# A change to a kernel

A Trainium2 kernel in Tile. Each change is traced through the code before it is run; then its result is given, and at the end why.

## The inputs

From the reference program:

~~~python
D_MODEL = 1024
BATCH = 1
SEQ = 1024
DEPTH = 1
MIX_WIDTH = D_MODEL
POOL_WIDTH = MIX_WIDTH // 2
POOL_WINDOWS = (2, 4, 8, 16)
N_POOL_GROUPS = len(POOL_WINDOWS)
POOL_GROUP = POOL_WIDTH // N_POOL_GROUPS
NA_WIDTH = MIX_WIDTH - POOL_WIDTH
NA_HEAD_DIM = 64
NA_HEADS = NA_WIDTH // NA_HEAD_DIM
GRID_W = 64
WIN_ROWS = 8
WIN_COLS = 16
COL_BLOCK = 16
COL_BAND = 2 * WIN_COLS
N_COL_BLOCKS = GRID_W // COL_BLOCK
D_FF = 4 * D_MODEL
IN_WIDTH = POOL_WIDTH + 3 * NA_WIDTH
EPS = 1e-6
kernel_name = "hybrid_pool_neighbourhood_attn_block"
_drawn_inputs = setup_inputs
def setup_inputs(seed: int = 0) -> dict:
    key = jax.random.key(seed)
    ks = jax.random.split(key, 12)
    f32 = jnp.float32
    x = jax.random.normal(ks[0], (BATCH, SEQ, D_MODEL), f32)
    norm_mix_g = 1.0 + 0.02 * jax.random.normal(ks[1], (DEPTH, D_MODEL), f32)
    w_in = jax.random.normal(ks[2], (DEPTH, D_MODEL, IN_WIDTH), f32) * D_MODEL ** -0.5
    w_pool = jax.random.normal(ks[3], (DEPTH, N_POOL_GROUPS, POOL_GROUP, POOL_GROUP), f32) * POOL_GROUP ** -0.5
    pool_scale = 1.0 + 0.1 * jax.random.normal(ks[4], (DEPTH, POOL_WIDTH), f32)
    rpb = 0.5 * jax.random.normal(ks[5], (DEPTH, NA_HEADS, 2 * WIN_ROWS - 1, 2 * WIN_COLS - 1), f32)
    w_out = jax.random.normal(ks[6], (DEPTH, MIX_WIDTH, D_MODEL), f32) * MIX_WIDTH ** -0.5
    norm_mlp_g = 1.0 + 0.02 * jax.random.normal(ks[7], (DEPTH, D_MODEL), f32)
    w_up = jax.random.normal(ks[8], (DEPTH, D_MODEL, D_FF), f32) * D_MODEL ** -0.5
    w_down = jax.random.normal(ks[9], (DEPTH, D_FF, D_MODEL), f32) * D_FF ** -0.5
    final_g = 1.0 + 0.02 * jax.random.normal(ks[10], (D_MODEL,), f32)
    return {"x": x, "norm_mix_g": norm_mix_g, "w_in": w_in, "w_pool": w_pool,
            "pool_scale": pool_scale, "rpb": rpb, "w_out": w_out,
            "norm_mlp_g": norm_mlp_g, "w_up": w_up, "w_down": w_down,
            "final_g": final_g}
def setup_inputs(seed=0):
    import zlib
    import numpy as np
    out = dict(_drawn_inputs(seed))
    spreads = {}
    factors = {'norm_mix_g': 4.407, 'norm_mlp_g': 3.445, 'final_g': 2.916}
    for name, (base, spread) in spreads.items():
        noise = np.random.default_rng([zlib.crc32(name.encode()), seed]).standard_normal(out[name].shape)
        drawn = base * np.exp(spread * noise) if base else spread * noise
        out[name] = __import__('jax').numpy.asarray(drawn.astype(out[name].dtype))
    for name, factor in factors.items():
        out[name] = (out[name] * factor).astype(out[name].dtype)
    return out
~~~

## The kernel

This version passes the check below.

~~~python
from contextlib import ExitStack
import concourse.bass as bass
import concourse.tile as tile
from concourse import mybir
from concourse.masks import make_identity
from concourse._compat import with_exitstack
F32 = mybir.dt.float32
F32R = mybir.dt.float32r
AF = mybir.ActivationFunctionType
ALU = mybir.AluOpType
PSUM = bass.MemoryType.PSUM
DRAM = bass.MemoryType.DRAM
P = 128
T = 1024
D = 1024
DFF = 4096
NC8 = 8
HALF = 512
WINDOWS = (2, 4, 8, 16)
GW = 64
EPS = 1e-6
BIG = 1e30
BANDS = ((0, 24, 0), (8, 32, 1), (24, 32, 1), (40, 24, 2))
WIDTHS = (24, 32, 24)
WOFF = (0, 24, 56)
WSUM = 80
KR = 12
FBLK = 2
@with_exitstack
def block_kernel(ctx, tc, x, norm_mix_g, w_in, w_pool, pool_scale, rpb, w_out,
                 norm_mlp_g, w_up, w_down, final_g, out):
    nc = tc.nc
    x = x[0]
    w_in = w_in[0]
    w_pool = w_pool[0]
    rpb = rpb[0]
    w_out = w_out[0]
    w_up = w_up[0]
    w_down = w_down[0]
    out = out[0]
    const = ctx.enter_context(tc.tile_pool(name="const", bufs=1))
    dram = ctx.enter_context(tc.tile_pool(name="dram", bufs=1, space=DRAM))
    psum = ctx.enter_context(tc.tile_pool(name="psum", bufs=2, space=PSUM))
    small = ctx.enter_context(tc.tile_pool(name="small", bufs=4))
    k2 = ctx.enter_context(tc.tile_pool(name="k2", bufs=4))
    k4 = ctx.enter_context(tc.tile_pool(name="k4", bufs=16))
    k16 = ctx.enter_context(tc.tile_pool(name="k16", bufs=4))
    def bank(tag):
        return psum.tile([P, 512], F32, tag=tag, name=f"ps_{tag}")
    def t2(name, dt=F32):
        return k2.tile([P, 512], dt, tag="k2", name=name)
    def t4(name, dt=F32):
        return k4.tile([P, 1024], dt, tag="k4", name=name)
    def t4w(name):
        return k4.tile([P, 1040], F32, tag="k4", name=name)
    def t16(name):
        return k16.tile([P, 4096], F32R, tag="k16", name=name)
    def r32(ap):
        return ap.bitcast(F32)
    ident = const.tile([P, P], F32, name="ident")
    make_identity(nc, ident)
    mhalf = const.tile([P, 1], F32, name="mhalf")
    nc.gpsimd.memset(mhalf, -0.5)
    psc = const.tile([P, 4], F32, name="psc")
    ef = const.tile([P, 4, 16], F32, name="ef")
    for g, w in enumerate(WINDOWS):
        for t in range(w // 2):
            nc.gpsimd.memset(ef[:, g, t:t + 1], w / (t + w // 2))
        for i in range(w // 2 - 1):
            nc.gpsimd.memset(ef[:, g, 8 + i:9 + i], w / (w - 1 - i))
    def split(hi, lo, src, lo_eng=None):
        nc.scalar.copy(out=hi, in_=src)
        (lo_eng or nc.vector).tensor_tensor(out=lo, in0=src, in1=r32(hi), op=ALU.subtract)
    def rstd(ssq):
        ms = small.tile([P, 1], F32, tag="ms", name="ms")
        if len(ssq) == 2:
            nc.gpsimd.tensor_scalar(out=ms, in0=ssq[0], scalar1=ssq[1], scalar2=EPS,
                                    op0=ALU.add, op1=ALU.add)
        else:
            nc.gpsimd.tensor_scalar(out=ms, in0=ssq[0], scalar1=EPS, scalar2=None, op0=ALU.add)
        rs = small.tile([P, 1], F32, tag="rs", name="rs")
        nc.gpsimd.tensor_tensor(out=rs, in0=ms, in1=mhalf, op=ALU.pow)
        return rs
    def sumsq(src, scratch):
        ssq = small.tile([P, 1], F32, tag="ssq", name="ssq")
        nc.scalar.activation(out=scratch, in_=src, func=AF.Square, scale=D ** -0.5, accum_out=ssq)
        return ssq
    def normed(src, gs, hn):
        n = D // len(gs)
        cuts = [slice(k * n, (k + 1) * n) for k in range(len(gs))]
        rs = rstd([sumsq(src[:, c], hn[:, c]) for c in cuts])
        for c, g in zip(cuts, gs):
            nc.vector.scalar_tensor_tensor(out=hn[:, c], in0=src[:, c], scalar=rs, in1=g,
                                           op0=ALU.mult, op1=ALU.mult)
    def transposed(hn, hi, lo, t0, tags):
        for g in range(2):
            pt = bank(tags[g])
            for k in range(4):
                c = 4 * g + k
                nc.tensor.transpose(pt[:, k * P:(k + 1) * P], hn[:, c * P:(c + 1) * P], ident)
            split(hi[g][:, :, t0:t0 + P], lo[g][:, :, t0:t0 + P],
                  pt.rearrange("p (k t) -> p k t", k=4))
    def three(ps, wh, wl, ah, al, first, last):
        nc.tensor.matmul(ps, wh, ah, start=first, stop=False)
        yield
        nc.tensor.matmul(ps, wh, al, start=False, stop=False)
        yield
        nc.tensor.matmul(ps, wl, ah, start=False, stop=last)
        yield
    later = []
    def step(k):
        if later and k % 4 == 0:
            later.pop(0)()
    def flush():
        while later:
            later.pop(0)()
    def run(steps):
        for k, _ in enumerate(steps):
            step(k)
    def quads(ts):
        return [t.rearrange("p (c t) -> p c t", c=4) for t in ts]
    vd = dram.tile([T, HALF], F32, name="vd")
    ad = dram.tile([T, D], F32, name="ad")
    di = dram.tile([8, 5, 16, KR, WSUM], F32, name="di")
    df = dram.tile([8, 8, 16, 8, WSUM], F32, name="df")
    def pieces(hi, lo, src, n, eng=None):
        w = src.shape[1] // n
        for k in range(n):
            sl = slice(k * w, (k + 1) * w)
            later.append(lambda sl=sl: split(hi[:, sl], lo[:, sl], src[:, sl], lo_eng=eng))
    def fetch(col):
        raw = t4("wraw").rearrange("p (c n) -> p c n", c=NC8)
        nc.sync.dma_start(out=raw, in_=w_in[:, col:col + P].rearrange("(c p) n -> p c n", p=P))
        wh = t4("wh", F32R).rearrange("p (c n) -> p c n", c=NC8)
        wl = t4("wl", F32R).rearrange("p (c n) -> p c n", c=NC8)
        return wh, wl, raw
    hh = quads([t16("hh0"), t16("hh1")])
    hl = quads([t16("hl0"), t16("hl1")])
    with ExitStack() as pv:
        vp = pv.enter_context(tc.tile_pool(name="vp", bufs=1))
        hp_ = pv.enter_context(tc.tile_pool(name="hn", bufs=2))
        wvh = vp.tile([P, NC8, HALF], F32R, name="wvh")
        wvl = vp.tile([P, NC8, HALF], F32R, name="wvl")
        gb = vp.tile([P, D], F32, name="gb")
        ones = vp.tile([1, P], F32, name="ones")
        grow = vp.tile([1, D], F32, name="grow")
        xts, raws = [], []
        def load_x(tt, parts=1):
            xt = t4("xt")
            n = D // parts
            for k in range(parts):
                nc.sync.dma_start(out=xt[:, k * n:(k + 1) * n],
                                  in_=x[tt * P:(tt + 1) * P, k * n:(k + 1) * n])
            xts.append(xt)
        tb = pv.enter_context(tc.tile_pool(name="tb", bufs=1))
        p0 = tb.tile([8, 15, 72], F32, name="p0")
        strip = tb.tile([P, 15, 32], F32, name="strip")
        nc.gpsimd.memset(ones, 1.0)
        nc.gpsimd.memset(p0, 0.0)
        nc.scalar.dma_start(out=grow, in_=norm_mix_g)
        load_x(0, 2)
        for i in range(4):
            raw = t4("wvraw").rearrange("p (c n) -> p c n", c=2)
            nc.sync.dma_start(out=raw, in_=w_in[2 * i * P:2 * (i + 1) * P, 1536:2048]
                              .rearrange("(c p) n -> p c n", p=P))
            raws.append(raw)
            if i == 1:
                load_x(1)
        nc.sync.dma_start(out=p0[:, :, 32:63], in_=rpb)
        with nc.allow_non_contiguous_dma(reason="512 scales"):
            nc.sync.dma_start(out=psc, in_=pool_scale.rearrange("o (g p) -> p (o g)", p=P))
        for tt in range(2, NC8):
            load_x(tt)
        gps = [bank("O") for _ in range(2)]
        for nh, ps in enumerate(gps):
            nc.tensor.matmul(ps, ones, grow[:, nh * HALF:(nh + 1) * HALF], start=True, stop=True)
        def norm_x(tt):
            hn = hp_.tile([P, D], F32, tag="hn", name="hn")
            normed(xts[tt], gps if tt == 0 else [gb], hn)
            return hn
        def project_v(tt):
            tsl = slice(tt * P, (tt + 1) * P)
            ps = bank("pp")
            for c in range(NC8):
                g, k = divmod(c, 4)
                run(three(ps, hh[g][:, k, tsl], hl[g][:, k, tsl], wvh[:, c, :], wvl[:, c, :],
                          c == 0, c == NC8 - 1))
            vs = t2("vs")
            nc.scalar.copy(out=vs, in_=ps)
            nc.sync.dma_start(out=vd[tsl, :], in_=vs)
        transposed(norm_x(0), hh, hl, 0, ("S", "T"))
        for nh, ps in enumerate(gps):
            nc.scalar.copy(out=gb[:, nh * HALF:(nh + 1) * HALF], in_=ps)
        nc.vector.tensor_scalar(out=p0, in0=p0, scalar1=-1.0, scalar2=None, op0=ALU.mult)
        for b in range(16):
            nc.sync.dma_start(out=strip[8 * b:8 * b + 8], in_=p0[:, :, 39 - b:71 - b])
        for c in range(NC8):
            split(wvh[:, c, :], wvl[:, c, :], raws[c // 2][:, c % 2, :])
        tf = tb.tile([P, 15, WSUM], F32, name="tf")
        ti = tb.tile([P, 16, WSUM], F32, name="ti")
        def build_tables():
            nc.gpsimd.memset(ti, BIG)
            for jt in range(3):
                w, o = WIDTHS[jt], WOFF[jt]
                so = 8 if jt == 0 else 0
                nc.vector.tensor_copy(out=tf[:, :, o:o + w], in_=strip[:, :, so:so + w])
                def keep(lo, hi, cm, cs, base):
                    nc.gpsimd.affine_select(
                        out=tf[:, :, o + lo:o + hi], in_=tf[:, :, o + lo:o + hi],
                        pattern=[[0, 15], [cs, hi - lo]], base=base + cs * lo,
                        channel_multiplier=cm, compare_op=ALU.is_ge, fill=BIG)
                if jt == 0:
                    keep(0, 24, -1, 8, 71)
                    keep(16, 24, 1, -8, 56)
                elif jt == 1:
                    keep(0, 32, -1, 8, 7)
                    keep(0, 32, 1, -8, 120)
                else:
                    keep(0, 8, -1, 8, 7)
                    keep(0, 24, 1, -8, 120)
            nc.vector.tensor_copy(out=ti[:, 4:12, :], in_=tf[:, 3:11, :])
        def store_tables():
            for s in range(4, 9):
                nc.sync.dma_start(out=di[:, s - 4].rearrange("h b r c -> b h (r c)"),
                                  in_=ti[:, 8 - s:8 - s + KR, :])
            for a in (0, 1, 2, 3, 5, 6, 7):
                nc.sync.dma_start(out=df[:, a].rearrange("h b r c -> b h (r c)"),
                                  in_=tf[:, 7 - a:15 - a, :])
        order = ["q0", "q1", 3, 2, "q2", 1, 0, "q3"]
        cols = []
        for o in order:
            if isinstance(o, str):
                cols += [512 + int(o[1]) * P, 1024 + int(o[1]) * P]
            else:
                cols.append(o * P)
        weights = [fetch(cols.pop(0))]
        def loaded():
            flush()
            w = weights.pop(0)
            if weights:
                pieces(*weights[0], 2, nc.gpsimd)
            if cols:
                weights.append(fetch(cols.pop(0)))
            return w
        hn = norm_x(1)
        for tt in range(NC8):
            if tt + 1 < NC8:
                transposed(hn, hh, hl, (tt + 1) * P, ("S", "T"))
            if tt + 2 < NC8:
                hn = norm_x(tt + 2)
            project_v(tt)
            if tt == 2:
                build_tables()
            if tt == 3:
                weights.append(fetch(cols.pop(0)))
            if tt == 5:
                pieces(*weights[0], 2, nc.gpsimd)
                flush()
            if tt == 4:
                store_tables()
    def project(w, pss, chunks=range(NC8), blocked=False):
        for th, ps in pss:
            sl = slice(th * HALF, (th + 1) * HALF)
            for c in chunks:
                g, k = divmod(c, 4)
                ah, al = hh[g][:, k, sl], hl[g][:, k, sl]
                if blocked:
                    ah = ah.rearrange("p (r j c) -> p j r c", r=8, j=4)
                    al = al.rearrange("p (r j c) -> p j r c", r=8, j=4)
                yield from three(ps, w[0][:, c, :], w[1][:, c, :], ah, al, c == 0, c == NC8 - 1)
    mixed = {}
    def pool_group(g, loaded):
        w = WINDOWS[g]
        wgt = loaded()
        u = t4w("u")
        nc.gpsimd.memset(u[:, 0:8], 0.0)
        nc.gpsimd.memset(u[:, 1032:1040], 0.0)
        for th in range(2):
            ps = bank("pp")
            yield from project(wgt, [(th, ps)])
            nc.scalar.copy(out=u[:, 8 + th * HALF:8 + (th + 1) * HALF], in_=ps)
        wg = k2.tile([P, 512], F32, tag="k2", name="wr")[:, :P]
        nc.sync.dma_start(out=wg, in_=w_pool[g])
        wgs = k2.tile([P, 512], F32R, tag="k2", name="wgs")
        plh, pll = [], []
        sums = [u, t4w("ps0")]
        def first():
            nc.vector.tensor_tensor(out=sums[1][:, 1:1040], in0=u[:, 0:1039], in1=u[:, 1:1040], op=ALU.add)
        def double(k, lo, hi):
            s, d = sums[-1], t4w("ps1")
            nc.vector.tensor_tensor(out=d[:, lo:hi], in0=s[:, lo - k:hi - k], in1=s[:, lo + k:hi + k], op=ALU.add)
            sums.append(d)
        def mean():
            s = sums[-1]
            nl, nr = w // 2, w // 2 - 1
            nc.vector.tensor_tensor(out=s[:, 8:8 + nl], in0=s[:, 8:8 + nl], in1=ef[:, g, 0:nl], op=ALU.mult)
            if nr:
                nc.vector.tensor_tensor(out=s[:, 1032 - nr:1032], in0=s[:, 1032 - nr:1032],
                                        in1=ef[:, g, 8:8 + nr], op=ALU.mult)
            nc.vector.scalar_tensor_tensor(out=u[:, 8:1032], in0=s[:, 8:1032], scalar=1.0 / w,
                                           in1=u[:, 8:1032], op0=ALU.mult, op1=ALU.subtract)
        def weights_split():
            split(wgs[:, :P], wgs[:, P:2 * P], wg)
        def parts(k):
            if k == 0:
                plh.append(t4("plh", F32R))
                pll.append(t4("pll", F32R))
            sl = slice(k * HALF, (k + 1) * HALF)
            split(plh[0][:, sl], pll[0][:, sl], u[:, 8 + k * HALF:8 + (k + 1) * HALF])
        chain = [first]
        k, lo, hi = 1, 1, 1040
        while 2 * k < w:
            lo, hi = lo + k, hi - k
            chain.append(lambda k=k, lo=lo, hi=hi: double(k, lo, hi))
            k *= 2
        later.extend(chain + [mean, weights_split, lambda: parts(0), lambda: parts(1)])
        def last():
            mixed[g] = t4("mx")
            for th in range(2):
                sl = slice(th * HALF, (th + 1) * HALF)
                ps = bank("pp")
                yield from three(ps, wgs[:, :P], wgs[:, P:2 * P], plh[0][:, sl], pll[0][:, sl], True, True)
                nc.scalar.activation(out=mixed[g][:, sl], in_=ps, func=AF.Copy, scale=psc[:, g:g + 1])
        return last
    with ExitStack() as pt_:
        bp = pt_.enter_context(tc.tile_pool(name="bp", bufs=1))
        qk = pt_.enter_context(tc.tile_pool(name="qk", bufs=10))
        sp = pt_.enter_context(tc.tile_pool(name="sp", bufs=4))
        bias = {}
        for e in range(2):
            for rb in range(2):
                bt = bp.tile([P, KR, WSUM], F32, name=f"bias{e}{rb}")
                nc.gpsimd.memset(bt, BIG)
                bias[e, rb] = bt
        def load_bias(h, e, rb):
            bt = bias[e, rb]
            if rb == 0:
                nc.sync.dma_start(out=bt[64:128], in_=di[h, 0:4].rearrange("s b r c -> (s b) r c"))
                nc.sync.dma_start(out=bt[0:64, 0:8, :], in_=df[h, 0:4].rearrange("s b r c -> (s b) r c"))
            else:
                nc.sync.dma_start(out=bt[0:80], in_=di[h].rearrange("s b r c -> (s b) r c"))
                nc.sync.dma_start(out=bt[80:128, 4:12, :], in_=df[h, 5:8].rearrange("s b r c -> (s b) r c"))
        def load_v(hp, j):
            c0, w, _ = BANDS[j]
            raw = t2("vraw").rearrange("p (c n) -> p c n", c=4)
            for c in range(4):
                src = bass.AP(vd.tensor, vd.offset + (c * 4 * GW + c0) * HALF + hp * P,
                              [[GW * HALF, 4], [HALF, w], [1, P]])
                nc.sync.dma_start(out=raw[:4 * w, c, :], in_=src)
            return raw
        def split_v(raw, j):
            w = BANDS[j][1]
            vhl = t4("vhl", F32R).rearrange("p (c s d) -> p c s d", c=4, s=4)
            split(vhl[:4 * w, :, 0:4:3, :], vhl[:4 * w, :, 1:3, :],
                  raw[:4 * w].rearrange("p c (e d) -> p c e d", e=2), lo_eng=nc.gpsimd)
            return vhl
        def tq(name):
            return qk.tile([P, T], F32R, tag="qk", name=name)
        def side(e):
            return slice(64 * e, 64 * e + 64), slice(64 - 64 * e, 128 - 64 * e)
        ready = {}
        def project_qk(hp, loaded, last_first=False):
            kl = tq("kl")
            q1 = [tq("q1") for _ in range(2)]
            k1 = [tq("k1") for _ in range(2)]
            ready[hp] = q1, k1, kl
            wgt = loaded()
            for th in range(2):
                ps = bank("pp")
                yield from project(wgt, [(th, ps)], blocked=True)
                for e in range(2):
                    me, ot = side(e)
                    psj = ps[me].rearrange("p (j n) -> p j n", j=4)
                    q5 = q1[e].rearrange("p (j b n) -> p j b n", j=4, b=2)
                    nc.scalar.mul(out=q5[me, :, th], in_=psj, mul=-0.125)
                    nc.vector.scalar_tensor_tensor(
                        out=q5[ot, :, th], in0=psj, scalar=-0.125,
                        in1=r32(q5[me, :, th]), op0=ALU.mult, op1=ALU.subtract)
            def evac(th, ps):
                sl = slice(th * HALF, (th + 1) * HALF)
                for e in range(2):
                    me, ot = side(e)
                    nc.scalar.copy(out=k1[e][me, sl], in_=ps[me])
                    nc.vector.tensor_tensor(out=kl[me, sl], in0=ps[me],
                                            in1=r32(k1[e][me, sl]), op=ALU.subtract)
                    nc.sync.dma_start(out=r32(k1[e][ot, sl]), in_=r32(k1[e][me, sl]))
            wgt = loaded()
            if last_first:
                pss = [(th, bank("pp")) for th in range(2)]
                yield from project(wgt, pss, range(4))
                yield from project(wgt, pss, range(4, NC8))
                for th, ps in pss:
                    evac(th, ps)
            else:
                for th in range(2):
                    ps = bank("pp")
                    yield from project(wgt, [(th, ps)])
                    evac(th, ps)
        tiles = [(hp, j, e, rb) for hp in range(4) for j in range(4) for e in range(2) for rb in range(2)]
        bs, vraw, vhls, state = [], {}, {}, {}
        def scores(i):
            hp, j, e, rb = tiles[i]
            q1, k1, kl = ready[hp]
            c0, w, jt = BANDS[j]
            n = KR * w
            me, _ = side(e)
            ks = (slice(4 * rb, 4 * rb + KR), slice(c0, c0 + w))
            qt = q1[e][:, (2 * j + rb) * P:(2 * j + rb + 1) * P]
            ps = bank("S")
            nc.tensor.matmul(ps[:, :n], qt, k1[e].rearrange("p (r c) -> p r c", c=GW)[:, ks[0], ks[1]],
                             start=True, stop=False)
            nc.tensor.matmul(ps[:, :n], qt[me], kl.rearrange("p (r c) -> p r c", c=GW)[me, ks[0], ks[1]],
                             start=False, stop=True)
            s = sp.tile([P, 384], F32, tag="s", name="s")
            mn = small.tile([P, 1], F32, tag="mn", name="mn")
            nc.vector.tensor_tensor_reduce(
                out=s[:, :n].rearrange("p (r c) -> p r c", c=w),
                in0=ps[:, :n].rearrange("p (r c) -> p r c", c=w),
                in1=bias[e, rb][:, :, WOFF[jt]:WOFF[jt] + w],
                scale=1.0, scalar=3e38, op0=ALU.add, op1=ALU.min, accum_out=mn)
            if j == 3 and hp < 3:
                load_bias(2 * hp + 2 + e, e, rb)
            return s, mn
        def softmax(i, s, mn):
            n = KR * BANDS[tiles[i][1]][1]
            sm = small.tile([P, 1], F32, tag="sm", name="sm")
            nc.scalar.activation(out=s[:, :n], in_=s[:, :n], func=AF.Exp,
                                 bias=mn, scale=-1.0, accum_out=sm)
            ri = small.tile([P, 1], F32, tag="ri", name="ri")
            nc.vector.reciprocal(out=ri, in_=sm)
            nc.gpsimd.tensor_scalar(out=s[:, :n], in0=s[:, :n], scalar1=ri,
                                    scalar2=1.0, op0=ALU.mult, op1=ALU.mult)
        def turned(i, s):
            w = BANDS[tiles[i][1]][1]
            pt = bank("T")
            for c in range(3):
                nc.tensor.transpose(pt[:4 * w, c * P:(c + 1) * P], s[:, c * 4 * w:(c + 1) * 4 * w], ident)
            pth = sp.tile([P, 3, 2, P], F32R, tag="pth", name="pth", bufs=2)
            split(pth[:4 * w, :, 0, :], pth[:4 * w, :, 1, :],
                  pt[:4 * w, :3 * P].rearrange("p (c q) -> p c q", c=3))
            return pth
        def values(i, pth):
            hp, j, e, rb = tiles[i]
            w = BANDS[j][1]
            if rb == 0:
                state["po"] = bank("O")
            po = state["po"]
            for c in range(3):
                nc.tensor.matmul(po[:, 256 * rb:256 * rb + 256],
                                 vhls[hp, j][:4 * w, c + rb, 2 * e:2 * e + 2, :],
                                 pth[:4 * w, c, :, :], start=(c == 0), stop=(c == 2))
            return po
        def gathered(i, po):
            hp, j, e, rb = tiles[i]
            if rb == 0:
                return
            me, ot = side(e)
            pov = po.rearrange("p (r l q) -> p r l q", r=2, l=2)
            o1 = sp.tile([P, 2, P], F32, tag="o1", name="o1", bufs=2)
            nc.scalar.copy(out=o1[me], in_=pov[ot, :, 0, :])
            nc.vector.tensor_tensor(out=o1[me], in0=pov[me, :, 0, :], in1=o1[me], op=ALU.add)
            bv = bs[hp].rearrange("p (r c) -> p r c", c=GW)[me, :, 16 * j:16 * j + 16]
            nc.vector.tensor_tensor(
                out=bv, in0=pov[me, :, 1, :].rearrange("p r (a b) -> p r a b", b=16),
                in1=o1[me].rearrange("p r (a b) -> p (r a) b", b=16), op=ALU.add)
        def wo_half(i):
            wos[i] = t16("woh"), t16("wol")
            for c in range(4):
                wo_chunk(i, c)
        def wo_chunk(i, c):
            raw = t4("woraw")
            nc.sync.dma_start(out=raw, in_=w_out[i * HALF + c * P:i * HALF + (c + 1) * P, :])
            cs = slice(c * D, (c + 1) * D)
            pieces(wos[i][0][:, cs], wos[i][1][:, cs], raw, 2)
        def out_half(ms, wo, tt, nh, ps):
            tl = slice((tt % 4) * P, (tt % 4 + 1) * P)
            for c in range(4):
                sl = slice(c * D + nh * HALF, c * D + (nh + 1) * HALF)
                yield from three(ps, ms[c][:, 0, tl], ms[c][:, 1, tl], wo[0][:, sl], wo[1][:, sl],
                                 c == 0, c == 3)
        def m_split(src, th, pool, tag):
            m = pool.tile([P, 1024], F32R, tag=tag, name="msp").rearrange("p (l t) -> p l t", l=2)
            split(m[:, 0, :], m[:, 1, :], src[:, th * HALF:(th + 1) * HALF])
            return m
        wos = {}
        ma, mb = [[], []], [[], []]
        def out_pools():
            wos[1] = t16("woh"), t16("wol")
            for th in range(2):
                for tt in range(4 * th, 4 * th + 4):
                    if tt % 2 == 0:
                        wo_chunk(1, tt // 2)
                    xt = t4("xt")
                    nc.sync.dma_start(out=xt, in_=x[tt * P:(tt + 1) * P, :])
                    for nh in range(2):
                        nsl = slice(nh * HALF, (nh + 1) * HALF)
                        ps = bank("pp")
                        yield from out_half(ma[th], wos[0], tt, nh, ps)
                        nc.vector.tensor_tensor(out=xt[:, nsl], in0=ps, in1=xt[:, nsl], op=ALU.add)
                    nc.sync.dma_start(out=ad[tt * P:(tt + 1) * P, :], in_=xt)
                    if th == 0:
                        later.append(lambda g=tt: ma[1].append(m_split(mixed[g], 1, qk, "qk")))
                    elif tt < 7:
                        later.append(lambda h=tt - 4: mb[0].append(m_split(bs[h], 0, k4, "k4")))
                if th == 0:
                    flush()
        def filler():
            finish = None
            for o in order[1:]:
                if isinstance(o, str):
                    steps = project_qk(int(o[1]), loaded, o == "q3")
                else:
                    steps = pool_group(o, loaded)
                if finish:
                    for _ in range(40):
                        next(steps)
                        yield
                    flush()
                    yield from finish()
                    finish = None
                if o == "q3":
                    later.extend(lambda g=g: ma[0].append(m_split(mixed[g], 0, k4, "k4")) for g in range(4))
                    for _ in range(32):
                        next(steps)
                        yield
                    flush()
                    wo_half(0)
                finish = yield from steps
            flush()
            yield from out_pools()
        for e in range(2):
            for rb in range(2):
                load_bias(e, e, rb)
        run(project_qk(0, loaded))
        vraw[0, 0] = load_v(0, 0)
        vhls[0, 0] = split_v(vraw[0, 0], 0)
        vraw[0, 1] = load_v(0, 1)
        fill = enumerate(filler())
        state["done"] = 0
        def pump(upto):
            while state["done"] < upto:
                k = next(fill, None)
                if k is None:
                    return
                state["done"] += 1
                step(k[0])
        soft, turn = {}, {}
        for i in range(len(tiles) + 3):
            if i < len(tiles):
                hp, j, e, rb = tiles[i]
                if (j, e, rb) == (0, 0, 0):
                    bs.append(t4("bt"))
                soft[i], mn = scores(i)
            if i - 2 in soft:
                turn[i - 2] = turned(i - 2, soft.pop(i - 2))
            if i < len(tiles):
                softmax(i, soft[i], mn)
                if i % 4 == 1:
                    v = i // 4 + 1
                    if v < 16:
                        vhls[divmod(v, 4)] = split_v(vraw[divmod(v, 4)], v % 4)
                    if v + 1 < 16:
                        vraw[divmod(v + 1, 4)] = load_v(*divmod(v + 1, 4))
            at = 11 * i if i < 46 else 506 + (i - 46) * 8.4
            pump(at + 5)
            po = values(i - 3, turn.pop(i - 3)) if i - 3 in turn else None
            pump(at + 11)
            if po is not None:
                gathered(i - 3, po)
        for _, k in fill:
            step(0)
        flush()
        mb[0].append(m_split(bs[3], 0, k4, "k4"))
    def load_up(b):
        uw = t16("uw").rearrange("p (l c n) -> p l c n", l=2, c=NC8)
        for k in range(FBLK):
            raw = t4("uraw").rearrange("p (c n) -> p c n", c=NC8)
            col = (FBLK * b + k) * P
            nc.sync.dma_start(out=raw, in_=w_up[:, col:col + P].rearrange("(c p) n -> p c n", p=P))
            split(uw[:, 0, :, k * P:(k + 1) * P], uw[:, 1, :, k * P:(k + 1) * P], raw)
        return uw
    def load_down(b):
        dw = t16("dw").rearrange("p (l k n) -> p l k n", l=2, k=FBLK)
        for k in range(FBLK):
            raw = t4("draw")
            row = (FBLK * b + k) * P
            nc.sync.dma_start(out=raw, in_=w_down[row:row + P, :])
            split(dw[:, 0, k], dw[:, 1, k], raw, lo_eng=nc.gpsimd)
        return dw
    h2p = ctx.enter_context(tc.tile_pool(name="h2p", bufs=1))
    h2h = [h2p.tile([P, 4, T], F32R, name=f"h2h{g}") for g in range(2)]
    h2l = [h2p.tile([P, 4, T], F32R, name=f"h2l{g}") for g in range(2)]
    gb2 = t4("gb2")
    nc.sync.dma_start(out=gb2, in_=norm_mlp_g[0].partition_broadcast(P))
    acc = []
    hn = None
    ups = {}
    def load_acc(tt):
        a = t4("acc")
        nc.sync.dma_start(out=a, in_=ad[tt * P:(tt + 1) * P, :])
        acc.append(a)
    load_acc(0)
    load_acc(1)
    for th in range(2):
        for tt in range(4 * th, 4 * th + 4):
            a = acc[tt]
            if tt + 2 < NC8:
                load_acc(tt + 2)
            for nh in range(2):
                nsl = slice(nh * HALF, (nh + 1) * HALF)
                ps = bank("pp")
                run(out_half(mb[th], wos[1], tt, nh, ps))
                nc.vector.tensor_tensor(out=a[:, nsl], in0=ps, in1=a[:, nsl], op=ALU.add)
            if hn is not None:
                transposed(hn, h2h, h2l, (tt - 1) * P, ("S", "T"))
            hn = t4("hn2")
            normed(a, [gb2], hn)
            if th == 0:
                mb[1].append(m_split(bs[tt], 1, k4, "k4"))
            if tt == 5:
                ups[0] = load_up(0)
    def up_half(uw, k, th, m, tag):
        sl = slice(th * HALF, (th + 1) * HALF)
        ps = bank(tag)
        for c in range(NC8):
            g, i = divmod(c, 4)
            run(three(ps, uw[:, 0, c, k * P:(k + 1) * P], uw[:, 1, c, k * P:(k + 1) * P],
                      h2h[g][:, i, sl], h2l[g][:, i, sl], c == 0, c == NC8 - 1))
        r = t2("r")
        nc.scalar.activation(out=r, in_=ps, func=AF.Relu)
        nc.vector.tensor_tensor(out=r, in0=r, in1=r, op=ALU.mult)
        split(m[:, 0, :], m[:, 1, :], r)
    nb = DFF // P // FBLK
    us, dws = [], []
    for b in range(nb):
        uw = ups.pop(b)
        dws.append(load_down(b))
        ms = [[t4("u", F32R).rearrange("p (l t) -> p l t", l=2) for th in range(2)]
              for k in range(FBLK)]
        us.append(ms)
        for th in range(2):
            for k in range(FBLK):
                up_half(uw, k, th, ms[k][th], ("S", "T")[k % 2])
            if b == 0 and th == 0:
                transposed(hn, h2h, h2l, 7 * P, ("O", "O"))
        if b + 1 < nb:
            ups[b + 1] = load_up(b + 1)
        if b == nb - 2:
            continue
        final = b == nb - 1
        if final:
            big = k16.tile([P, 4, D], F32, tag="k16", name="big")
            gbf = big[:, 3]
            nc.sync.dma_start(out=gbf, in_=final_g.partition_broadcast(P))
        terms = [(m, dw, k) for ms, dw in zip(us, dws) for k, m in enumerate(ms)]
        pending = None
        for tt in range(NC8):
            tl = slice((tt % 4) * P, (tt % 4 + 1) * P)
            for nh in range(2):
                nsl = slice(nh * HALF, (nh + 1) * HALF)
                ps = bank(("pp", "O")[nh])
                for i, (m, dw, k) in enumerate(terms):
                    m = m[tt // 4]
                    run(three(ps, m[:, 0, tl], m[:, 1, tl], dw[:, 0, k, nsl], dw[:, 1, k, nsl],
                              i == 0, i == len(terms) - 1))
                a = acc[tt][:, nsl]
                nc.vector.tensor_tensor(out=a, in0=ps, in1=a, op=ALU.add)
                if not final:
                    continue
                y = big[:, tt % 3]
                ssq = [sumsq(a, y[:, nsl])] + (ssq if nh else [])
                if tt == NC8 - 1:
                    nc.vector.tensor_tensor(out=big[:, 2, nsl], in0=a, in1=gbf[:, nsl], op=ALU.mult)
            if final and tt < NC8 - 1:
                nc.vector.scalar_tensor_tensor(out=y, in0=acc[tt], scalar=rstd(ssq), in1=gbf,
                                               op0=ALU.mult, op1=ALU.mult)
                nc.sync.dma_start(out=out[tt * P:(tt + 1) * P, :], in_=y)
        us, dws = [], []
    rs = rstd(ssq)
    nc.scalar.mul(out=y[:, :HALF], in_=big[:, 2, :HALF], mul=rs)
    nc.scalar.dma_start(out=out[T - P:, :HALF], in_=y[:, :HALF])
    nc.vector.tensor_scalar(out=y[:, HALF:], in0=big[:, 2, HALF:], scalar1=rs,
                            scalar2=None, op0=ALU.mult)
    nc.sync.dma_start(out=out[T - P:, HALF:], in_=y[:, HALF:])
_INS = ['x', 'norm_mix_g', 'w_in', 'w_pool', 'pool_scale', 'rpb', 'w_out',
        'norm_mlp_g', 'w_up', 'w_down', 'final_g']
_OUTS = [((1, 1024, 1024), 'float32')]
def kernel(**inputs):
    import numpy as _np
    import concourse.bacc as _bacc
    import concourse.tile as _tile
    from concourse import mybir as _mybir
    from concourse.bass_utils import run_bass_kernel_spmd as _run
    nc = _bacc.Bacc("TRN2", target_bir_lowering=False, num_devices=1)
    arrays, args = {}, []
    for name in _INS:
        a = _np.ascontiguousarray(inputs[name])
        arrays[f"in_{name}_dram"] = a
        args.append(nc.dram_tensor(f"in_{name}_dram", a.shape, _mybir.dt.from_np(a.dtype), kind="ExternalInput").ap())
    for i, (shape, dtype) in enumerate(_OUTS):
        dt = _mybir.dt.from_np(_np.dtype(dtype))
        args.append(nc.dram_tensor(f"out_{i}_dram", shape, dt, kind="ExternalOutput").ap())
    with _tile.TileContext(nc, schedule_with_timeline_sim=True) as tc:
        block_kernel(tc, *args)
    r = _run(nc, [arrays], core_ids=[0])
    return r.results[0]["out_0_dram"]
~~~

## The check

Each version is built for the chip and then run in the instruction-level simulator with its race detector on. The run must end, and the outputs must be finite and agree with the reference within bounds. A version can fail by a data race, a semaphore race, a deadlock, NaN or inf, wrong values, a read of memory that it has not written, or a refusal by the build. The simulator fills memory that was never written with NaN and refuses most reads of bytes that still belong to an earlier tile. Tile gives a tile its slot at its first write; tiles of one tag take their slots in the order in which the code first writes them, while other ready work may be reordered; a deadlock over slots is found when the kernel is built. The race detector takes semaphore waits and drains, with what follows from them, as order. Queue order serves between TensorE's matmuls and transposes, except in the row-tile case below; on another engine it does not order a compute instruction's write after an earlier compute instruction's read, whatever the distance. It also counts as data races, when nothing orders them, two engines on one PSUM bank and 32-partition quadrant, reads included; two matmuls from different row tiles of one tiling mode into one bank and quadrant; and two Pool instructions in which different Q7 cores both read or both write the same 16 partitions, the cores being counted from each operand's start partition. A wait on an engine's compute instruction covers its earlier compute instructions. Most reads of SBUF or PSUM bytes last written under another tensor's name are refused, padding included.

## Change 1, to the kernel above

~~~diff
--- before.py
+++ after.py
@@ -561,7 +561,7 @@
                         vhls[divmod(v, 4)] = split_v(vraw[divmod(v, 4)], v % 4)
                     if v + 1 < 16:
                         vraw[divmod(v + 1, 4)] = load_v(*divmod(v + 1, 4))
-            at = 11 * i if i < 46 else 506 + (i - 46) * 8.4
+            at = 11 * i if i < 34 else 374 + (i - 34) * 9.0
             pump(at + 5)
             po = values(i - 3, turn.pop(i - 3)) if i - 3 in turn else None
             pump(at + 11)
~~~

### Trace

1. The diff has one hunk, in the main attention loop. `at` keeps slope 11 only while `i < 34` (before: `i < 46`), then becomes `374 + (i - 34) * 9.0` (before: `506 + (i - 46) * 8.4`). It sets how many filler steps `pump(at + 5)` and `pump(at + 11)` emit between tiles. No shape, tag or operand changes. What moves is the code order of filler instructions relative to `scores`, `softmax`, `turned`, `values`: the "qk" and "k4" tiles, and the "pp" bank against "S", "T" and "O".

2. Continuity of the formula. At i = 33 both give 363; at i = 34 the new one gives 374, equal to 11 * 34. At i = 45 the old gives 495, the new 473. At i = 46 it is 506 against 482, and at i = 66 it is 674 against 662. So from i = 35 the filler lags, by up to 24 steps at i = 46.

3. What does the filler contain, in yields? `three` yields 3; `project` over 8 chunks and one `ps` yields 24. `project_qk` yields 48 for q and 48 for k, 96 in all. `pool_group` yields 48, and its `last` yields 2 * 3 = 6. With `order[1:]` = q1, 3, 2, q2, 1, 0, q3:
 - q1: 1 to 96.
 - group 3: to 144, leaving `finish` set.
 - group 2: 40 + 6 + 8, to 198.
 - q2: 40 + 6 + 56, to 300.
 - group 1: 48, to 348.
 - group 0: 40 + 6 + 8, to 402.
 - q3: 40 + 6 to 448, then 32 to 480, `wo_half(0)`, then 24 to 504.
 - `out_pools`: 8 * 2 * 12 = 192, to 696.

4. When must each head pair be ready? `scores(i)` reads `q1, k1, kl = ready[hp]`, with hp changing at i = 16, 32, 48. `ready[hp]` is filled when the generator starts, but the bytes of `k1` and `kl` are written only in `evac`, after the project's yields.
 For hp = 1, q1's last evacuation runs on the 97th `next`; before i = 16 the count is 11 * 15 + 11 = 176. That leaves ample margin.
 For hp = 2, the last evacuation runs on reaching the 301st `next`; before i = 32 the count is 341 + 11 = 352. That also closes, and neither trip is altered by the hunk.

5. For hp = 3: `project_qk(3, loaded, True)` takes the `last_first` branch. Both `project(wgt, pss, range(4))` and `project(wgt, pss, range(4, NC8))` yield completely before `for th, ps in pss: evac(th, ps)`. So no element of `k1` or `kl` of hp 3 is written until the `next` after yield 504, which is number 505.
 Before the change, i = 47 ended with 506 + 8.4 + 11 = 525.4, so 526 steps had run and the evacuation preceded `scores(48)`.
 After it, i = 47 gives `at` = 374 + 13 * 9 = 491, and `pump(502)` stops with `state["done"]` at 502. Two matmuls of q3 and both `evac` calls remain.

6. Could something else in i = 48 run the evacuation first? The loop body does `bs.append(t4("bt"))` and then `soft[i], mn = scores(i)` at once; its first pump comes later. There `at` = 500, so `pump(505)` makes the 505th `next` and emits `evac`, but after the scores. `flush` and `later` do not advance the generator, and `evac` is not queued in `later`. Nothing closes the gap.

7. What does `scores(48)` read? tiles[48] = (3, 0, 0, 0). `ready[3]` exists since q3 began at step 403, so no KeyError arises. `q1` was evacuated after the q projection, so it is written. The first matmul takes `k1[0]` rows 0 to 11, columns 0 to 23, on all partitions; the second takes `kl` on partitions 0 to 63. Neither tile has a write earlier in the code. Dependencies follow code order, so the scheduler sees the later `evac` as a write after this read and cannot move it ahead. The tiles have no slot from a first write either; whatever bytes were used would be fresh or left by an earlier "qk" tile.

8. The remaining places. `softmax` and `turned` keep their order with `scores`. `vraw` and `vhls` do not depend on the pump. `out_pools` uses `bs[h]` for h up to 2 through `later`, and these are finished sooner relative to a slower filler. The tail `for _, k in fill: step(0)` drains what is left, so no step is lost.

9. Forecast: the slower pump leaves the filler at 502 when 505 is needed, so the first scores of the last head pair read `k1` and `kl` before anything has written them. This is fixed by code order on every schedule. A slot deadlock at the build, since the read precedes the first write, is the less likely form; a refused read of unwritten memory is the expected one.

Verdict before the run: it reads memory that it has not written, or goes out of bounds (chance of passing: 3 in 100).

### Result

The version read memory that it had not written, or went out of bounds.

~~~text
RuntimeError: Attempt to read data for sbuf tensor k1_2397 (id: 388) accessed memory that's potentially conflicting with
  - k1_853 (line 358, id: 109)
~~~

## Trying a fix

Steps 5 to 7 found this fault: k1_2397 is likely the last head pair's `k1[0]`, read by `scores(48)` over bytes still belonging to the earlier k1_853. The repair must draw the filler's 505th step before that read, leaving the slower curve as written.

~~~diff
--- before.py
+++ after.py
@@ -551,4 +551,6 @@
                 if (j, e, rb) == (0, 0, 0):
                     bs.append(t4("bt"))
+                    if hp == 3:
+                        pump(505)
                 soft[i], mn = scores(i)
             if i - 2 in soft:
~~~

At i = 48 the count rises from 502 to 505 before `scores(48)`, so both `evac` calls precede it; hp 1 and 2 were already early enough. The following `pump(505)` becomes empty, so the order of the "k4" writes barely moves from a version that had reached the simulator. The remaining risk is a fault behind the stopped read, in the "k4" slots when `woraw`, `xt`, `vhl` and `bt` meet, or in a late bank race. It looks small. Chance of passing: 90 in 100.

The patched version passed the check.

The run confirms that drawing the filler to step 505 before `scores(48)` removes the refused read, and no fault showed behind it; the patched version was not run on a chip. The patch cures the fault and keeps the slower curve whole. Steps 503 and 504 and the `evac` calls have to stand before `scores(48)` in any case; the 505th step also brings the `flush()` and the first loads and first matmul of `out_pools` ahead of it in the code, which the fault did not need. Moving the knee to i = 36, with `396 + (i - 36) * 9.0`, would reach 506 in time; not run.

## Why change 1 failed

The deciding rule, that most reads of bytes still belonging to an earlier tile are refused, this one among them, comes from the check. Before the change the pump total protected the read: 526 steps stood in the code ahead of `scores(48)`. Nothing else ties the filler to the tile loop.

By the code, a chip would also be harmed: the matmuls stand before the writes and would use stale keys for tile 48. Not run.

The trace in hindsight. Steps 3, 5 and 6 decided it, and they hold: the yield count to 504, the stop at 502, and no pump between that stop and the read. The result settles the doubt left in step 9: the build went through without a slot deadlock, and the read was refused because the bytes belonged to an older `k1`, as step 7 allowed. The patched version passed with the slower curve in place, so the curve hid no second fault that the check finds.

To carry over. When a pacing formula sets how much generated code is emitted between consumers, count the yields up to the producer's last write and compare them with the pump total reached before each consumer's first read.
